# A change to a kernel

A Trainium2 kernel in Tile. Each change is traced through the code before it is run; then its result is given, and at the end why.

## The inputs

From the reference program:

~~~python
D_MODEL = 1024
BATCH = 1
SEQ = 1024
DEPTH = 1
CHUNK = 128
GM_GROUPS = 8
GM_WIDTH = 512
GM_GROUP_DIM = GM_WIDTH // GM_GROUPS
N_HEADS = 8
N_KV_HEADS = 2
HEAD_DIM = 64
Q_PER_KV = N_HEADS // N_KV_HEADS
Q_WIDTH = N_HEADS * HEAD_DIM
KV_WIDTH = N_KV_HEADS * HEAD_DIM
WINDOW = 128
BLOCK = 128
N_BRANCH = 2
D_FF = ((-(-8 * D_MODEL // 3) + 255) // 256) * 256
IN_WIDTH = 2 * GM_WIDTH + Q_WIDTH + 2 * KV_WIDTH + N_BRANCH * D_MODEL
N_MOD = 6
EPS = 1e-6
NEG_INF = -1e30
kernel_name = "hybrid_gmlp_swa_alibi_adaln_encoder"
_drawn_inputs = setup_inputs
def setup_inputs(seed: int = 0) -> dict:
    key = jax.random.key(seed)
    ks = jax.random.split(key, 20)
    f32 = jnp.float32
    def nrm(k, shape, scale):
        return jax.random.normal(k, shape, f32) * scale
    def gain(k, shape):
        return 1.0 + 0.02 * jax.random.normal(k, shape, f32)
    L, D = DEPTH, D_MODEL
    return {
        "x": nrm(ks[0], (BATCH, SEQ, D), 1.0),
        "c": nrm(ks[1], (BATCH, D), 1.0),
        "w_ada": nrm(ks[2], (L, D, N_MOD * D), 0.5 * D ** -0.5),
        "b_ada": nrm(ks[3], (L, N_MOD * D), 0.02),
        "norm1_g": gain(ks[4], (L, D)),
        "w_in": nrm(ks[5], (L, D, IN_WIDTH), D ** -0.5),
        "gm_v_g": gain(ks[6], (L, GM_WIDTH)),
        "gm_w_s": nrm(ks[7], (L, GM_GROUPS, CHUNK, CHUNK), CHUNK ** -0.5),
        "gm_b_s": gain(ks[8], (L, GM_GROUPS, CHUNK)),
        "q_norm_g": gain(ks[9], (L, HEAD_DIM)),
        "k_norm_g": gain(ks[10], (L, HEAD_DIM)),
        "attn_sink": nrm(ks[11], (L, N_HEADS), 0.5),
        "w_a": nrm(ks[12], (L, GM_WIDTH, D), GM_WIDTH ** -0.5),
        "w_b": nrm(ks[13], (L, Q_WIDTH, D), Q_WIDTH ** -0.5),
        "w_o": nrm(ks[14], (L, D, D), D ** -0.5),
        "norm2_g": gain(ks[15], (L, D)),
        "w_ffn_in": nrm(ks[16], (L, D, 2 * D_FF), D ** -0.5),
        "w_ffn_out": nrm(ks[17], (L, D_FF, D), D_FF ** -0.5),
    }
def setup_inputs(seed=0):
    import zlib
    import numpy as np
    out = dict(_drawn_inputs(seed))
    spreads = {}
    factors = {'b_ada': 2.792,
     'norm1_g': 8.0,
     'gm_v_g': 8.0,
     'gm_b_s': 8.0,
     'q_norm_g': 8.0,
     'k_norm_g': 8.0,
     'attn_sink': 8.0,
     'norm2_g': 8.0}
    for name, (base, spread) in spreads.items():
        noise = np.random.default_rng([zlib.crc32(name.encode()), seed]).standard_normal(out[name].shape)
        drawn = base * np.exp(spread * noise) if base else spread * noise
        out[name] = __import__('jax').numpy.asarray(drawn.astype(out[name].dtype))
    for name, factor in factors.items():
        out[name] = (out[name] * factor).astype(out[name].dtype)
    return out
~~~

## The kernel

This version passes the check below. Parts that the changes do not touch are left out, as marked.

~~~python
from contextlib import ExitStack
import concourse.bass as bass
import concourse.tile as tile
from concourse import mybir
from concourse.masks import make_identity
from concourse._compat import with_exitstack
F32 = mybir.dt.float32
F32R = mybir.dt.float32r
BF16 = mybir.dt.bfloat16
AF = mybir.ActivationFunctionType
ALU = mybir.AluOpType
AX = mybir.AxisListType
# ... lines 13 to 16 left out
KT = D // P
# ... lines 18 to 36 left out
class Plan:
    COST = {"v512": 0.6, "v1024": 1.14, "p512": 0.66, "a512": 0.52, "a1024": 0.95, "small": 0.2,
            "load": 0.4, "pair": 0.8, "row": 0.4, "none": 0.0, "store": 0.6, "mm": 2.72, "few": 0.45, "pow": 1.5}
    WAIT = {"V": 0.08, "A": 0.08, "T": 0.4, "G": 0.1, "load": 3.5, "pair": 4.8, "row": 4.6, "none": 0.0, "store": 4.0}
    def __init__(self):
        self.ops, self.last, self.users = [], {}, {}
    def add(self, eng, cost, fn, reads=(), writes=()):
# ... lines 44 to 57 left out
    def order(self, free):
# ... lines 59 to 61 left out
        for i, (eng, cost, *_) in enumerate(self.ops):
            if eng == "T":
# ... lines 64 to 115 left out
):
# ... lines 117 to 129 left out
    V, A, G, T = (Engine(e) for e in (nc.vector, nc.scalar, nc.gpsimd, nc.tensor))
# ... lines 131 to 138 left out
    psum = ctx.enter_context(pool("psum", 4, space=PSUM))
# ... lines 140 to 144 left out
        return psum.tile([P, 512], F32, tag="mm", name=nm("mm"))
    def at_bank():
        return psum.tile([P, 512], F32, tag="at", name=nm("at"))
# ... lines 148 to 194 left out
    def mm3(out, a, b, first, last):
        T.matmul(out, a[0], b[0], start=first, stop=False)
        T.matmul(out, a[0], b[1], start=False, stop=False)
        T.matmul(out, a[1], b[0], start=False, stop=last)
# ... lines 199 to 201 left out
    ones = const.tile([P, P], F32, tag="ones", name="ones")
    V.memset(ones, 1.0)
    zeros = const.tile([P, P], F32R, tag="zeros", name="zeros")
    V.tensor_scalar(zeros, ones, 0.0, None, op0=ALU.mult)
# ... lines 206 to 218 left out
    def silu_rows():
        pcs = [at_bank() for _ in range(2)]
        for i, pc in enumerate(pcs):
            T.matmul(pc, ident[:, i : i + 1].to_broadcast([P, P]), crow, start=True, stop=True)
# ... lines 223 to 285 left out
    def bias_base():
        d0, d1 = tmp()[:, :384], tmp()[:, :384]
        G.iota(d0, pattern=[[1, 384]], base=-P, channel_multiplier=-1,
# ... lines 289 to 300 left out
    def open_bank(bank, one, zero):
        T.matmul(bank, zero, one.unsqueeze(1).to_broadcast([P, 4, P]), start=True, stop=False)
    def keep_going(bank, one, zero, n):
        for _ in range(n):
            T.matmul(bank, zero, one.unsqueeze(1).to_broadcast([P, 4, P]), start=False, stop=False)
    def rstd(sums, n, r):
        ms = sm(5, "ms")
        V.tensor_scalar(ms[:, :n], sums, 1.0 / D, EPS, op0=ALU.mult, op1=ALU.add)
        G.tensor_tensor(r[:, :n], ms[:, :n], nhalf[:, :n], op=ALU.pow)
    def col_rstd(ss, n, r):
        pt = at_bank()
        for i in range(n):
            T.matmul(pt[:, i : i + 1], ss[:, i * P : (i + 1) * P], ones[:, 0:1], start=True, stop=True)
        rstd(pt[:, :n], n, r)
    def spread(r, n):
        bc = at_bank()
        for i in range(n):
            T.transpose(bc[:, i * P : (i + 1) * P], r[:, i : i + 1].to_broadcast([P, P]), ident)
# ... lines 319 to 339 left out
    def kv_norms(banks, n):
# ... lines 341 to 353 left out
        G.tensor_tensor(r[:, : 2 * n], ms[:, : 2 * n], nhalf[:, : 2 * n], op=ALU.pow)
# ... lines 355 to 368 left out
    def k_transpose(i, kds):
        n = len(kds)
        pt = at_bank()
        for h in range(NKV):
            for a, kd in enumerate(kds):
                o = (h * n + a) * P
                T.transpose(pt[:, o : o + P], kd[:, h].rearrange("p a b -> p (a b)"), ident)
# ... lines 376 to 379 left out
    def q_norm(q):
# ... lines 381 to 386 left out
        G.tensor_tensor(r, ms, nhalf[:, :NH], op=ALU.pow)
# ... lines 388 to 401 left out
    def q_transpose(qhls, qdst):
        for g, qhl in enumerate(qhls):
            pt = at_bank()
            for j in range(4):
                T.transpose(pt[:, j * P : (j + 1) * P].bitcast(F32R),
# ... lines 407 to 413 left out
    def scores(b, koff, kv, qs):
# ... lines 415 to 419 left out
        for j in range(QPK):
            h = kv * QPK + j
            ps = at_bank()
            T.matmul(ps[:, :n], qs[:, h, :], kbuf[:, 0, kv, kc], start=True, stop=False)
            T.matmul(ps[:, :n], qs[:, h, :], kbuf[:, 1, kv, kc], start=False, stop=True)
# ... lines 425 to 444 left out
    def transposed(lbs):
        pts = []
        for c in range(0, lbs[0].shape[-1], P):
            pt = at_bank()
            for j in range(QPK):
                T.transpose(pt[:, j * P : (j + 1) * P], lbs[j][:, c : c + P], ident)
# ... lines 451 to 455 left out
    def values(b, koff, kv, pts, vts, i, oH, oL):
        lo = window(b, koff)[0]
        po = at_bank()
        for sb, pt in enumerate(pts):
            vt = vts[lo + sb]
            for e in range(2):
                T.matmul(po, vt[:, kv, :], pt[e], start=sb + e == 0,
# ... lines 463 to 469 left out
        split(o.rearrange("p (j t) -> p j t", t=P), oH[rows, :, cols], oL[rows, :, cols], G)
# ... lines 471 to 532 left out
    def half(hf):
        base = hf * NT
        koff = 0 if hf == 0 else NT - 1
        if hf == 0:
# ... lines 537 to 540 left out
            xh, qh = halo[:, :KT, :], halo[:, KT:, :]
# ... lines 542 to 560 left out
            A.activation(sm(QPK, "es"), ones[:, :QPK], AF.Silu)
# ... lines 562 to 572 left out
            def column_sums(q, last=False):
                for i in range(NT):
                    T.matmul(total[:, i * P : (i + 1) * P], q[:, i * P : (i + 1) * P], ones,
                             start=False, stop=last and i == NT - 1)
            square(0)
            square(1)
            add(0, 1)
            column_sums(sq[0])
            square(2)
            square_dve(3)
            add(2, 3)
            column_sums(sq[2])
            square_dve(5)
            square(4)
            silu_cond(cond[:1])
            add(4, 5)
            column_sums(sq[4])
            square(6)
            square_dve(7)
            silu_cond(cond[1:], 1)
            A.activation(silu_col, ccol, AF.Silu)
            add(6, 7)
            column_sums(sq[6], True)
            root = sm(5, "ms")
            A.activation(root[:, :NT], total.rearrange("p (a b) -> p a b", b=P)[:, :, 0], AF.Sqrt, scale=1.0 / D, bias=epsc)
            wq, wk = ([wpool.tile([P, UNIT], F32R, tag=x, name=nm(x)) for x in ("wh", "wl")]
                      for _ in range(2))
            ada_dot(r[:, 0, :], SC1, then=ada_base)
            V.reciprocal(rcol[0][:, :NT], root[:, :NT])
            ada_dot(r[:, 1, :], SH1)
            rp = at_bank()
            kbk = [at_bank() for _ in range(2)]
            for bank in kbk:
                open_bank(bank, identr, zeros)
            keep_going(kbk[0], identr, zeros, ZEROS[1])
            for i in range(NT):
                T.transpose(rp[:, i * P : (i + 1) * P], rcol[0][:, i : i + 1].to_broadcast([P, P]), ident)
            tot4 = at_bank()
            dot1 = tot4[:, 2 * P : 3 * P]
            for i in range(KT):
                T.matmul(dot1, r1[:, 0, i * P : (i + 1) * P], silu_col[:, i : i + 1].to_broadcast([P, P]),
                         start=i == 0, stop=i == KT - 1)
            hH = [hid(), hid()]
            hL = [hid(), hid()]
        else:
            hH, hL = h_next
            in_order[0] = True
        nkv = NT + 1 - 2 * hf
        qps = [mm_bank() for _ in range(NT)]
        late = []
        if hf == 1:
            kbk = [at_bank() for _ in range(3)]
            kps = [kbk[t][:, :256] for t in range(nkv)]
        for k in range(KT):
            if hf == 0:
                x = xt[k]
                sh = mod[:, SH1 + k : SH1 + k + 1]
                if k < KT - 1:
                    r = ada_pair(k + 1) if k else r1
                V.scalar_tensor_tensor(
                    out=x, in0=x, scalar=mod[:, SC1 + k : SC1 + k + 1],
                    in1=rb if k else rp, op0=ALU.mult, op1=ALU.mult)
                A.activation(hH[k // 4][:, k % 4, :], x, AF.Identity, bias=sh)
                def low_part(w, w0, cs):
                    V.tensor_tensor(w[1][:, cs], w0[:, cs], w[0][:, cs].bitcast(F32), op=ALU.subtract)
                if k == 0:
                    first_cols, last_cols = slice(0, 512), slice(512, UNIT)
                    V.tensor_copy(wq[0][:, first_cols], wq0[:, first_cols])
                    low_part(wq, wq0, first_cols)
                    A.copy(wk[0][:, first_cols], wk0[:, first_cols])
                elif k == 1:
                    low_part(wk, wk0, first_cols)
                    low_part(wq, wq0, last_cols)
                elif k == 2:
                    low_part(wk, wk0, last_cols)
                if k:
                    for w, w0 in lows:
                        low_part(w, w0, slice(0, UNIT))
                lows = []
                if k == 0:
                    rb = ss_tile()[:, :HALF]
                    A.copy(rb, rp)
                    kbk.append(at_bank())
# ... lines 656 to 661 stand in the diff
                    V.tensor_tensor(xh[:, b, :], xh[:, b, :],
                                    tot4[:, P : 2 * P].unsqueeze(1).to_broadcast([P, 4, P]), op=ALU.mult)
                    for a in range(b.start, b.stop):
                        halo_mod(xh, a)
                    A.copy(hl4[:, b, :], xh[:, b, :])
                def halo_low(b):
                    V.tensor_tensor(hl4[:, b.start + KT : b.stop + KT, :], xh[:, b, :],
                                    hl4[:, b, :].bitcast(F32), op=ALU.subtract)
                def halo_products(b, wk):
                    for a in range(b.start, b.stop):
                        o = (a % 4) * 256
                        mm3(kps[NT], (hl4[:, a, :], hl4[:, KT + a, :]),
                            [w[:, o : o + 256] for w in wk], a == 0, a == KT - 1)
                fours = slice(0, 4), slice(4, 8)
                if k == KT // 2:
                    halo_four(fours[0])
                    wk_halo = wk
                elif k == KT - 1:
                    halo_four(fours[1])
                src = w_kv[1] if k == 4 else w_q[(k + 1) // 2] if k % 2 and k < KT - 1 else None
                if src is not None:
                    raw = raw_unit(src)
                    w_next = [wpool.tile([P, UNIT], F32R, tag=x, name=nm(x)) for x in ("wh", "wl")]
                if k == 1:
                    load(wk0[:, 512:], wk_half[1])
                    load(xh.rearrange("p a b -> p (a b)"), xA[:, KT * HALF :])
                cast = (w_next[0], raw) if src is not None else None
                if k < KT - 1:
                    ada_dot(r[:, 0, :], SC1 + k + 1, cast, dot=None if k else dot1[:, :1])
                if k == 3:
                    V.reciprocal(rcol[0][:, NT:], root[:, NT:])
                V.scalar_tensor_tensor(out=hL[k // 4][:, k % 4, :], in0=x, scalar=sh,
                                       in1=hH[k // 4][:, k % 4, :].bitcast(F32),
                                       op0=ALU.add, op1=ALU.subtract)
                if k == 0:
                    A.copy(wq[0][:, last_cols], wq0[:, last_cols])
                elif k == 1:
                    A.copy(wk[0][:, last_cols], wk0[:, last_cols])
                if k < KT - 1:
                    ada_dot(r[:, 1, :], SH1 + k + 1)
                if k == KT - 1:
                    build_bias(*base_bias, range(BIAS, NH))
                if k in (KT // 2, KT - 1):
                    halo_low(fours[k == KT - 1])
                if src is not None:
                    lows.append((w_next, raw))
                    if k == 4:
                        wk = w_next
                    else:
                        wq_next = w_next
                if k == KT - 2:
                    load(cd, silu_c)
                if k == KT - 1:
                    hd_store(0, load)
            elif k == 0:
                wq, wk = early.pop(0), early.pop(0)
            if hf == 1:
                if k in (0, 2, 4):
                    wq_raw = raw_unit(w_q[k // 2 + 1])
                if k == 2:
                    wk_raw = raw_unit(w_kv[1])
                if k == 4:
                    wk = unit(None, V, wk_raw)
                if k in (1, 3, 5):
                    wq_next = unit(None, V, wq_raw)
                for _ in range((0, 3, 3, 2, 2, 2, 2, 2)[k]):
                    ada_late(*ada_loaded.pop(0), silu_c)
                if k < 7:
                    ada_load()
            sts = [(hH[k // 4][:, k % 4, t * P : (t + 1) * P], hL[k // 4][:, k % 4, t * P : (t + 1) * P])
                   for t in range(NT)]
            ksts = sts if hf == 0 else sts[1:]
            oq, ok = (k % 2) * 512, (k % 4) * 256
            q_parts = [(qps[t], sts[t], wq, oq, 512, True, True) for t in range(NT)]
            k_parts = [(kps[t], ksts[t], wk, ok, 256, hf == 1, hf == 1 or t % 2)
                       for t in range(len(ksts))]
            for group in ((q_parts, k_parts) if hf == 1 and k == 4 else (q_parts + k_parts,)):
                if hf == 0:
                    if k == 4:
                        passes, late = [(e, q_parts) for e in range(3)], [(e, k_parts) for e in range(3)]
                    elif k == 0:
                        passes, late = [(0, group), (2, group), (1, q_parts)], [(1, k_parts)]
                    else:
                        passes, late = [(0, q_parts)] + late + [(0, k_parts), (1, group), (2, group)], []
                elif k == 0:
                    passes = [(e, part) for part in (q_parts[:3], q_parts[3:], k_parts) for e in (None, 2)]
# ... lines 748 to 756 stand in the diff
                        for e1 in ((0, 1) if e is None else (e,)):
                            T.matmul(ps, st[e1 // 2], w[e1 % 2][:, o : o + n],
                                     start=k + e1 == 0 and first,
                                     stop=bool(k == KT - 1 and e1 == 2 and last))
            if hf == 0 and k == KT // 2:
                halo_products(fours[0], wk_halo)
            if hf == 0 and k == KT - 1:
                halo_products(fours[1], wk)
            if k % 2 == 1 and k < KT - 1:
                wq = wq_next
        in_order[0] = False
        if hf == 0:
            attention_constants()
            hd_store(1, ordered_store)
        vts = {}
        if hf == 1:
            G.tensor_copy(kbuf[:, :, :, 0 : 2 * P], kbuf[:, :, :, 3 * P : 5 * P].bitcast(F32))
            vts[0], vts[1] = halo_v[3], halo_v[4]
        qs = [midt(F32R, 16), midt(F32R, 16)]
        wvs = [unit(w_v[0], V)]
        in_order[0] = True
        qraw = midt(F32, 4)
        for t in range(NT):
            (V.tensor_copy if t % 2 else A.copy)(qraw[:, t, :], qps[t])
        kraw, banks = [], []
        for b in range(3):
            w = 512 if hf == 0 and b < 2 else 256
            r = attp.tile([P, 512], F32, tag="pt", name=nm("kraw"), bufs=6)
            (V.tensor_copy if b % 2 else A.copy)(r[:, :w], kbk[b][:, :w])
            banks.append((r, w))
            kraw += [r[:, i : i + 256] for i in range(0, w, 256)]
        def v_product(k):
            wv = wvs[k // 2]
            o = (k % 2) * 512
            for t in range(NT):
                cols = slice(t * P, (t + 1) * P)
                mm3(vps[t], (hH[k // 4][:, k % 4, cols], hL[k // 4][:, k % 4, cols]),
                     (wv[0][:, o : o + 512], wv[1][:, o : o + 512]), k == 0, k == KT - 1)
        srcs = [w_u[k] for k in range(4)] + [w_gb[0], w_ga[0], w_gb[1], w_ga[1], w_s]
        srcs += [w_ab[0], w_ab[1]]
        units = []
        ups = []
        gates0 = []
        due = [0]
        def prepare(eng=G):
            if srcs:
                units.append(unit(srcs.pop(0), eng))
        def begin_unit():
            r = raw_unit(srcs.pop(0))
            h, l = (wpool.tile([P, UNIT], F32R, tag=x, name=nm(x)) for x in ("wh", "wl"))
            A.copy(h, r)
            units.append((h, l))
            return lambda: V.tensor_tensor(l, r, h.bitcast(F32), op=ALU.subtract)
        def prepare_due():
            for _ in range(due[0]):
                prepare()
            due[0] = 0
        def gate_part(wg, pg, ks):
            for k in ks:
                kc = slice(k * P, (k + 1) * P)
                mm3(pg, (wg[0][:, kc], wg[1][:, kc]),
                    (hH[k // 4][:, k % 4, :], hL[k // 4][:, k % 4, :]), k == 0, k == KT - 1)
        def gate(wg):
            pg = mm_bank()
            gate_part(wg, pg, range(KT))
            return pg
        def u_filler(k, ts):
            wu = units[k // 2]
            if not ups:
                ups.extend(mm_bank() for _ in range(NT))
            o = (k % 2) * 512
            for t in ts:
                cols = slice(t * P, (t + 1) * P)
                mm3(ups[t], (hH[k // 4][:, k % 4, cols], hL[k // 4][:, k % 4, cols]),
                     (wu[0][:, o : o + 512], wu[1][:, o : o + 512]), k == 0, k == KT - 1)
            if k == KT - 1:
                for t in ts:
                    A.copy(ut[:, t, :], ups[t])
            if k % 2 and ts[-1] == NT - 1:
                due[0] += 1
# ... lines 837 to 887 left out
        for t in range(NT):
# ... lines 889 to 892 left out
            if t < NT - 1:
# ... lines 894 to 896 left out
                if t == NT - 2:
                    A.activation(sm(QPK, "es"), ones[:, :QPK], AF.Exp)
# ... lines 899 to 916 left out
        for s in range(nw):
# ... lines 918 to 946 left out
            if s == nw - 1:
# ... lines 948 to 951 left out
                G.tensor_tensor(vr, vr, nhalf[:, :NT], op=ALU.pow)
# ... lines 953 to 993 left out
        for ct in range(4):
            pt = at_bank()
            for t in range(NT):
                T.transpose(pt[:, t * P : (t + 1) * P], ut[:, t, ct * P : (ct + 1) * P], ident)
# ... lines 998 to 1183 left out
    def multiply(w, part, t, o, first):
        for k in range(4):
# ... lines 1186 to 1188 left out
            for j, (p, q) in enumerate(((h, x), (h, y), (l, x))):
                T.matmul(o, p, q, start=first and k + j == 0, stop=k == 3 and j == 2,
# ... lines 1191 to 1322 left out
    def out_products(merged):
# ... lines 1324 to 1336 left out
        add = plan.add
# ... lines 1338 to 1376 left out
        def make(key, parts, to=None):
# ... lines 1378 to 1407 left out
        def product(p, name):
# ... lines 1409 to 1417 left out
            add("T", "mm", go, [w + "h", w + "l"] + [f"{t}{x}{k}" for x in "hl" for k in KS],
# ... lines 1419 to 1441 left out
        def square(get, tn, hf, d):
# ... lines 1443 to 1458 left out
            add("G", "store", lambda: store(x1d[d * P : (d + 1) * P, hf * HALF : (hf + 1) * HALF], get()),
# ... lines 1460 to 1530 left out
        def col_sums():
            norm["pt"] = at_bank()
            for i in range(NT):
                T.matmul(norm["pt"][:, i : i + 1], sq[0][:, i * P : (i + 1) * P], ones[:, 0:1],
# ... lines 1535 to 1538 left out
        def root():
            G.tensor_tensor(rcol[2][:, :NT], norm["ms"][:, :NT], nhalf[:, :NT], op=ALU.pow)
# ... lines 1541 to 1557 left out
        for n, (p, name) in enumerate(third):
            product(p, name)
            if n == 0:
                add("T", "few", col_sums, ["ss"], ["pt"])
                add("V", "small", root_ms, ["pt"], ["ms"])
                add("G", "pow", root, ["ms"], ["rcol"])
            elif n == 1:
                add("T", "few", spread_out, ["rcol"], ["rb"])
# ... lines 1566 to 1579 left out
        for q in range(2):
            add("T", "mm", None, [f"h{x}{k}" for x in "hl" for k in range(4 * q, 4 * q + 4)]
                + [names["g", 0] + x for x in "hl"], [])
        add("T", "few", None, ["ss"], [])
        plan.run({"V": 4.9, "A": 3.6, "T": 0.0})
# ... lines 1585 to 1785 left out
    def prepare(to, n=99):
# ... lines 1787 to 1825 left out
    with tc.manual_schedule():
# ... lines 1827 to 1915 left out
        def put(q, hf, d, cs=slice(0, Q)):
# ... lines 1917 to 1958 left out
        def step_mm(n, d, cs=slice(0, Q), out=None):
# ... lines 1960 to 1965 left out
            for j, (p, q) in enumerate(((0, 0), (0, 1), (1, 0))):
                T.matmul(o[:, cs], w[p][:, ds], w[q][:, ts], start=opens and j == 0,
# ... lines 1968 to 2012 left out
def _layout(inputs):
# ... lines 2014 to 2020 left out
    def col(v):
        return v.reshape(-1, 128).T
    a = {k: np.asarray(v) for k, v in inputs.items()}
    x = a["x"][0]
    xt = x.T
# ... lines 2026 to 2028 left out
    ada = a["w_ada"][0].T.reshape(6, 8, 128, 1024)
# ... lines 2030 to 2039 left out
    out = {
# ... lines 2041 to 2044 left out
        "cols": np.concatenate([col(a["b_ada"][0]), col(a["norm1_g"][0]), col(a["norm2_g"][0]),
                                a["gm_b_s"][0].T, col(a["c"][0])], axis=1),
# ... lines 2047 to 2064 left out
def kernel(**inputs):
# ... lines 2066 to 2080 left out
    return _np.ascontiguousarray(got.T)[None]
~~~

## The check

Each version is built for the chip and then run in the instruction-level simulator with its race detector on. The run must end, and the outputs must be finite and agree with the reference within bounds. A version can fail by a data race, a semaphore race, a deadlock, NaN or inf, wrong values, a read of memory that it has not written, or a refusal by the build. The simulator fills memory that was never written with NaN and refuses most reads of bytes that still belong to an earlier tile. Tile gives a tile its slot at its first write; tiles of one tag take their slots in the order in which the code first writes them, while other ready work may be reordered; a deadlock over slots is found when the kernel is built.

## Change 1, to the kernel above

~~~diff
--- before.py
+++ after.py
@@ -656,6 +656,8 @@
                     kps = [kbk[t // 2][:, (t % 2) * 256 : (t % 2 + 1) * 256] for t in range(nkv)]
                 elif k == 2:
                     A.activation(qh, xh, AF.Square)
+                    for n in (4, 2, 1):
+                        G.tensor_tensor(qh[:, :n, :], qh[:, :n, :], qh[:, n : 2 * n, :], op=ALU.add)
                 elif k == 3:
                     A.activation(root[:, NT:], tot4[:, 0:1], AF.Sqrt, scale=1.0 / D, bias=epsc)
                 def halo_four(b):
@@ -748,9 +750,8 @@
                 else:
                     passes = ((None, group), (2, group))
                 for p, (e, part) in enumerate(passes):
-                    if (hf, k, p) == (0, 2, 1):
-                        for a in range(KT):
-                            T.matmul(tot4[:, 0:1], qh[:, a, :], ones[:, 0:1], start=a == 0, stop=a == KT - 1)
+                    if (hf, k, p) == (0, 3, 1):
+                        T.matmul(tot4[:, 0:1], qh[:, 0, :], ones[:, 0:1], start=True, stop=True)
                     elif (hf, k, p) == (0, 3, len(passes) - 1):
                         T.transpose(tot4[:, P : 2 * P], rcol[0][:, NT:].to_broadcast([P, P]), ident)
                     for ps, st, w, o, n, first, last in part:
~~~

### Trace

1. The diff, hunk by hunk.
 - Hunk 1, under `elif k == 2`: three `G.tensor_tensor` adds fold `qh` (SBUF, `halo[:, KT:, :]`) in place for n = 4, 2, 1.
 - Hunk 2, pass loop: the eight accumulating matmuls into `tot4[:, 0:1]` at (hf, k, p) = (0, 2, 1) go. One matmul over `qh[:, 0, :]` at (0, 3, 1) replaces them, with `start=True, stop=True`. The transpose into `tot4[:, P : 2 * P]` stays at (0, 3, last). No tag or shape is added.

2. The fold. `D_MODEL` = 1024 gives KT = 8, and `xh, qh = halo[:, :KT, :], halo[:, KT:, :]` gives `qh` eight blocks.
 - n = 4: blocks 0..3 += blocks 4..7.
 - n = 2: blocks 0..1 += blocks 2..3.
 - n = 1: block 0 += block 1.
 Each input was written by `A.activation(qh, xh, AF.Square)` or by the previous add. The two inputs never overlap, and the output coincides exactly with in0. Block 0 ends as the sum of all eight squares, so one contraction with `ones[:, 0:1]` equals the former eight. The arithmetic closes.

3. Engine legality of the fold. `qh` lies in SBUF, so the Trainium skill's rule that GpSimd has no PSUM access (PSUM page) is not met here. The adds depend on each other across instructions, which the framework tracks through tile accesses; each Q7 core serves its own 16 partitions, and the adds combine only blocks along the free dimension. No core reads partitions that another core wrote. The Square on ScalarE before them and the matmul after them are cross-engine dependencies that the framework tracks through tile accesses. This closes.

4. Does pass index 1 exist at k = 3? At k = 0, `late` is `[(1, k_parts)]`. At k = 1 the passes consume it and `late` becomes `[]`; k = 2 leaves it `[]`. At k = 3, `passes = [(0, q_parts)] + late + [(0, k_parts), (1, group), (2, group)]` has length 4, so p runs 0..3. The condition (0, 3, 1) holds once, and the `elif` at (0, 3, 3) holds once. The matmul and the transpose are both emitted, in that order.

5. Who reads `tot4[:, 0:1]`, and where is that read in the code order? The reader is `A.activation(root[:, NT:], tot4[:, 0:1], AF.Sqrt, scale=1.0 / D, bias=epsc)` under `elif k == 3`. It stands in the first part of the k = 3 trip, before `sts`, `passes` and the loop `for p, (e, part) in enumerate(passes)`. By hand:
 - Before the change: k = 2 Square; k = 2, p = 1 matmuls write column 0; k = 3 Sqrt reads it; k = 3 reciprocal; k = 3, p = 3 transpose.
 - After: k = 2 Square and adds; k = 2 passes write nothing to `tot4`; k = 3 Sqrt reads column 0; k = 3 reciprocal; k = 3, p = 1 matmul writes column 0; p = 3 transpose.
 The read now precedes its only intended writer.

6. Could scheduling repair this? Dependencies are drawn from the order in which accesses are traced. The Sqrt and the later matmul form a write-after-read pair, so the matmul is made to wait for the Sqrt. Reordering cannot move the write ahead. The order is fixed, so this is not an unordered race, and there is no cycle: the Sqrt needs nothing from the matmul.

7. Did anything else write column 0 of this `tot4`? The printed earlier writer is `T.matmul(dot1, ...)` with `dot1 = tot4[:, 2 * P : 3 * P]`, columns 256..383. Its `start` clears has_written bits over the bank but leaves the data alone (PSUM page of the Trainium skill). `ada_dot(..., dot=None if k else dot1[:, :1])` also names a column of `dot1`, column 256. The transpose writes columns 128..255, and only later. Column 0 is unwritten in this tile.

8. What do those bytes hold? Tag `"at"` has four slots in `psum`. Before `tot4` come `rp` and the two banks of `kbk`, and earlier `silu_rows` takes `at_bank()` twice. `tot4` is therefore beyond the fourth tile of the tag and takes a reused slot. Column 0 still belongs to an earlier tile, which the simulator refuses; had it never been written it would be NaN-filled.

9. Remaining consumers: `V.reciprocal(rcol[0][:, NT:], root[:, NT:])` and the transpose would carry the bad value into `halo_four` at k = 4. A run not stopped at the read would have wrong or NaN halo keys, but that comes later than the read itself.

10. Weighing. The fold, pass index and GpSimd operands hold. The k = 3 Sqrt reads `tot4[:, 0:1]` before the moved matmul writes it, on every schedule. The forecast is a refused read of bytes not written by this tile, with NaN or wrong values only as a downstream effect.

Verdict before the run: it reads memory that it has not written, or goes out of bounds (chance of passing: 3 in 100).

### Result

The version read memory that it had not written, or went out of bounds.

~~~text
RuntimeError: Attempt to read data for psum tensor at_25_231 (id: 7) accessed memory that's potentially conflicting with
  - at_12_159 (line 147, id: 1)
~~~

## Trying a fix

Step 5 found it: the k = 3 Sqrt stands before the matmul that fills its input. As steps 7 and 8 foresaw, the read of at_25_231, by its place `tot4`, meets column 0 while those bytes still belong to at_12_159, allocated at line 147 in `at_bank`.

~~~diff
--- before.py
+++ after.py
@@ -659,6 +659,4 @@
                     for n in (4, 2, 1):
                         G.tensor_tensor(qh[:, :n, :], qh[:, :n, :], qh[:, n : 2 * n, :], op=ALU.add)
-                elif k == 3:
-                    A.activation(root[:, NT:], tot4[:, 0:1], AF.Sqrt, scale=1.0 / D, bias=epsc)
                 def halo_four(b):
                     V.tensor_tensor(xh[:, b, :], xh[:, b, :],
@@ -691,6 +689,4 @@
                 if k < KT - 1:
                     ada_dot(r[:, 0, :], SC1 + k + 1, cast, dot=None if k else dot1[:, :1])
-                if k == 3:
-                    V.reciprocal(rcol[0][:, NT:], root[:, NT:])
                 V.scalar_tensor_tensor(out=hL[k // 4][:, k % 4, :], in0=x, scalar=sh,
                                        in1=hH[k // 4][:, k % 4, :].bitcast(F32),
@@ -753,4 +749,6 @@
                     if (hf, k, p) == (0, 3, 1):
                         T.matmul(tot4[:, 0:1], qh[:, 0, :], ones[:, 0:1], start=True, stop=True)
+                        A.activation(root[:, NT:], tot4[:, 0:1], AF.Sqrt, scale=1.0 / D, bias=epsc)
+                        V.reciprocal(rcol[0][:, NT:], root[:, NT:])
                     elif (hf, k, p) == (0, 3, len(passes) - 1):
                         T.transpose(tot4[:, P : 2 * P], rcol[0][:, NT:].to_broadcast([P, P]), ident)
~~~

The code order becomes matmul at p = 1, Sqrt, reciprocal, transpose at p = 3, then `halo_four` at k = 4, so each read follows its writer. No tile is added. The Sqrt and reciprocal merely stand later in their engines' code; the remaining risk is a left-out use of `root` or a slot dependency, or a rounding shift from the folded sum, all of which look small. Chance of passing: 90 in 100.

The patched version passed the check.

The run confirms that the Sqrt and reciprocal, placed after the matmul at (0, 3, 1), cure the fault in the simulator; the patched version was not run on a chip. The fold, the single matmul and its later place all stay. The patch gives up the early place of the Sqrt and reciprocal, which now follow the k = 3 `ada_dot` calls in the code. Another place to mend was the matmul's condition, moved back into the k = 2 passes.

## Why change 1 failed

The deciding rule comes from the framework: dependencies follow the order in which accesses are traced, so a read traced before its only intended writer never waits for it. Before the change the eight matmuls at `(0, 2, 1)` protected these lines, since they were traced one trip ahead of the Sqrt. A chip would be harmed too (not run): PSUM keeps old data, so the Sqrt would take a stale value into the halo's scale.

The trace in hindsight. Steps 5 and 6 decided it, and both hold. Step 8 relied on a call of `silu_rows` that is not printed to show a reused slot; the message settles that doubt by naming an earlier `at` tile, and with it the choice left there between an earlier tile's bytes and never-written ones. The patched version keeps the fold and the single matmul, so steps 2 and 3 are borne out in the simulator. Step 9 named only a downstream effect, which the patched version does not have.

To carry over. When a producer is moved to a later trip or pass of an unrolled loop, find its consumer in traced order. A consumer at the head of the same trip reads before a write placed in that trip's pass loop.
